# A change to a kernel

A Trainium2 kernel in Tile for eight cores. Each change is traced through the code before it is run; then its result is given, and at the end why.

## The inputs

From the reference program:

~~~python
D_MODEL = 1024
BATCH = 1
SEQ = 4096
DEPTH = 1
MIX_WIDTH = D_MODEL
A_WIDTH = MIX_WIDTH // 2
A_HEADS = 4
A_HEAD_DIM = A_WIDTH // A_HEADS
CHUNK = 128
CONV_K = 5
B_WIDTH = MIX_WIDTH - A_WIDTH
B_HEAD_DIM = 64
B_Q_HEADS = B_WIDTH // B_HEAD_DIM
B_KV_HEADS = 2
Q_PER_KV = B_Q_HEADS // B_KV_HEADS
WINDOW = 128
BLOCK = 128
N_BUCKETS = 32
MAX_DISTANCE = 128
EPS = 1e-6
NEG_INF = -1e30
IN_COLS = (2 * A_WIDTH + A_WIDTH + A_WIDTH + A_WIDTH + 4 * A_HEADS
           + B_WIDTH + 2 * B_KV_HEADS * B_HEAD_DIM + B_WIDTH)
kernel_name = 'hybrid_mlstm_swa_parallel_heads'
_drawn_inputs = setup_float32
def setup_float32(seed: int = 0) -> dict:
    key = jax.random.key(0)
    ks = jax.random.split(key, 12)
    f32 = jnp.float32
    x = jax.random.normal(ks[0], (BATCH, SEQ, D_MODEL), f32)
    norm_w = 1.0 + 0.02 * jax.random.normal(ks[1], (DEPTH, D_MODEL), f32)
    w_in = jax.random.normal(ks[2], (DEPTH, D_MODEL, IN_COLS), f32) * (D_MODEL ** -0.5)
    conv_w = jax.random.normal(ks[3], (DEPTH, CONV_K, 2 * A_WIDTH), f32) * (CONV_K ** -0.5)
    conv_b = 0.02 * jax.random.normal(ks[4], (DEPTH, 2 * A_WIDTH), f32)
    ig_b = 0.1 * jax.random.normal(ks[5], (DEPTH, 2 * A_HEADS), f32)
    fg_b = (jnp.tile(jnp.linspace(3.0, 6.0, A_HEADS, dtype=f32), 2)[None, :]
            + 0.1 * jax.random.normal(ks[6], (DEPTH, 2 * A_HEADS), f32))
    gate_b = jnp.concatenate([ig_b, fg_b], axis=-1)
    mhn_w = 1.0 + 0.02 * jax.random.normal(ks[7], (DEPTH, A_WIDTH), f32)
    sink = 0.5 * jax.random.normal(ks[8], (DEPTH, B_Q_HEADS), f32)
    rel_bias = 0.5 * jax.random.normal(ks[9], (N_BUCKETS, B_Q_HEADS), f32)
    w_out = jax.random.normal(ks[10], (DEPTH, MIX_WIDTH, D_MODEL), f32) * (MIX_WIDTH ** -0.5)
    final_norm_w = 1.0 + 0.02 * jax.random.normal(ks[11], (D_MODEL,), f32)
    return {'x': x, 'norm_w': norm_w, 'w_in': w_in, 'conv_w': conv_w, 'conv_b': conv_b,
            'gate_b': gate_b, 'mhn_w': mhn_w, 'sink': sink, 'rel_bias': rel_bias,
            'w_out': w_out, 'final_norm_w': final_norm_w}
def setup_float32(seed=0):
    import zlib
    import numpy as np
    out = dict(_drawn_inputs(seed))
    spreads = {}
    factors = {'norm_w': 3.337,
     'conv_b': 46.183,
     'mhn_w': 23.536,
     'sink': 64.0,
     'rel_bias': 3.081,
     'final_norm_w': 8.004}
    for name, (base, spread) in spreads.items():
        noise = np.random.default_rng([zlib.crc32(name.encode()), seed]).standard_normal(out[name].shape)
        drawn = base * np.exp(spread * noise) if base else spread * noise
        out[name] = jnp.asarray(drawn.astype(out[name].dtype))
    for name, factor in factors.items():
        out[name] = (out[name] * factor).astype(out[name].dtype)
    return out
def setup_inputs():
    return {k: jnp.asarray(v).astype(jnp.bfloat16) for k, v in setup_float32(0).items()}
~~~

## The kernel

This version passes the check below.

~~~python
import math
import ml_dtypes
import numpy as np
import concourse.bass as bass
import concourse.tile as tile
from concourse import mybir
from concourse.kernels.custom_comms.mesh import (
    tile_mesh_allgather_device,
    tile_mesh_alltoall_device,
)
F32 = mybir.dt.float32
BF = mybir.dt.bfloat16
AF = mybir.ActivationFunctionType
ALU = mybir.AluOpType
AX = mybir.AxisListType
GROUPS = [list(range(8))]
NEG = -1e30
EPS = 1e-6
LN2 = math.log(2.0)
LN_SCALE = -0.5 * math.log(128.0)
DBG = None
def input_shard_spec():
    return {}
def _bucket(rel):
    n = abs(rel)
    ret = 16 if rel > 0 else 0
    if n < 8:
        return ret + n
    starts = [8, 12, 16, 23, 32, 46, 64, 91]
    return ret + 7 + sum(1 for s in starts if n >= s)
def _consts():
    bf = np.zeros((128, 128 + 512 + 512 + 512 + 128), np.float32)
    bf[0, 1664:1792] = 1.0
    bf[64, 1664:1792] = 1.0
    bf[:, 0:128] = np.eye(128)
    s = np.arange(128)[:, None]
    t = np.arange(128)[None, :]
    bf[:, 128:640] = np.tile(np.where(s <= t, 0.0, NEG), (1, 4))
    bf[:, 640:1152] = np.tile(np.where(s >= t, 0.0, NEG), (1, 4))
    for d in range(512):
        rel = d - 255
        if d < 511 and abs(rel) <= 128:
            bf[_bucket(rel), 1152 + d] = 1.0
        else:
            bf[32, 1152 + d] = NEG
    f = np.zeros((128, 160), np.float32)
    f[:, 0:128] = np.eye(128)
    for p in range(128):
        half, q, r = p // 64, (p % 64) // 32, p % 32
        if r < 12:
            rep, h = r // 4, r % 4
            f[p, 128 + q * 4 + h] = 1.0
            if half == 0 and rep == 0:
                f[p, 136 + q * 4 + h] = 1.0
            f[p, 144] = -1.0 if rep >= 1 else 0.0
            f[p, 145] = -1.0 if rep >= 2 else 0.0
            f[p, 146 + (half * 8 + q * 4 + h) % 14] = 0.0
    g = np.zeros((128, 16), np.float32)
    for p in range(128):
        half, q, r = p // 64, (p % 64) // 32, p % 32
        if r < 12:
            g[p, half * 8 + q * 4 + r % 4] = 1.0
    f = np.concatenate([f[:, :146], g], axis=1)
    core = np.zeros((8, 128, 16), np.float32)
    for c in range(8):
        core[c, :, 0] = 1.0 if c > 0 else 0.0
        core[c, :, 1] = 1.0 if c < 7 else 0.0
        core[c, :, 2] = 0.0 if c > 0 else NEG
        core[c, :, 3] = 0.0 if c < 7 else NEG
        core[c, 0:32, 4 + c] = 1.0
        core[c, 32:64, 4 + 7 - c] = 1.0
        core[c, (c // 4) * 32 + c % 4, 12] = 1.0
        core[c, :, 13] = 1.0 if c < 4 else 0.0
        core[c, :, 14] = 0.0 if c < 4 else 1.0
    return bf.astype(ml_dtypes.bfloat16), f, core
def kernel(tc, ins, outs):
    nc = tc.nc
    cbf_np, cf_np, core_np = _consts()
    cbf_d = nc.inline_tensor(cbf_np, name="cbf")
    cf_d = nc.inline_tensor(cf_np, name="cf")
    core_d = nc.inline_tensor(core_np, name="corec")
    x = ins["x"][0]
    w_in = ins["w_in"][0]
    w_out = ins["w_out"][0]
    out = outs[0][0]
    import contextlib
    ET = mybir.EngineType
    es = contextlib.ExitStack()
    with es:
        cp = es.enter_context(tc.tile_pool(name="const", bufs=1, side="left"))
        pp = es.enter_context(tc.psum_pool(name="ps", bufs=1))
        dp = es.enter_context(tc.tile_pool(name="dr", bufs=1, space=bass.MemoryType.DRAM))
        e2s = contextlib.ExitStack()
        e2 = e2s.enter_context(tc.tile_pool(name="e2", bufs=1, side="left"))
        early = contextlib.ExitStack()
        ep = early.enter_context(tc.tile_pool(name="early", bufs=1, side="right"))
        es.enter_context(tc.manual_schedule(engines={ET.PE, ET.Activation, ET.DVE, ET.Pool}))
        NB = {"M": 4, "A": 2, "T": 1, "V": 1}
        def bank(shape, dt=F32, tag="M"):
            return pp.tile(shape, dt, tag=tag, name="bank" + tag, bufs=NB[tag])
        def dbg(name, ap):
            if DBG is None:
                return
            d = nc.dram_tensor(name, list(ap.shape), ap.dtype)
            nc.sync.dma_start(out=d[...], in_=ap)
            DBG[name] = 1
        clock = [0.0]
        def mm(out, lhsT, rhs, **kw):
            n = 1
            for d in rhs.shape[1:]:
                n *= d
            clock[0] += max(n, 56) / 1950.0
            return nc.tensor.matmul(out, lhsT, rhs, **kw)
        def tr(out, in_, idn):
            clock[0] += 0.066
            return nc.tensor.transpose(out, in_, idn)
        act = nc.scalar.activation
        vec = nc.vector
        flags = set()
        def need(flag):
            while flag not in flags:
                yield None
        def until(t):
            while clock[0] < t:
                yield None
        def run(streams, optional=()):
            st = [[g, tot, 0.0, False] for g, tot in streams]
            op = [[g, tot, 0.0, True] for g, tot in optional]
            while st:
                progressed = False
                for e in sorted(st + op, key=lambda e: e[2] / e[1]):
                    try:
                        c = next(e[0])
                    except StopIteration:
                        (op if e[3] else st).remove(e)
                        progressed = True
                        break
                    if c is not None:
                        e[2] += c
                        progressed = True
                        break
                if not progressed:
                    clock[0] += 0.5
        pid = nc.sync.partition_id()
        xs = cp.tile([128, 6, 1024], BF, name="xs")
        for i in range(4):
            nc.sync.dma_start(out=xs[:, 1 + i, :], in_=x[bass.ds(pid * 512 + i * 128, 128), :])
        cbf = cp.tile([128, 1792], BF, name="cbf_s")
        cf = cp.tile([128, 162], F32, name="cf_s")
        pc = cp.tile([128, 16], F32, name="pc_s")
        prow = ep.tile([128, 128], BF, name="prow")
        nc.vector.memset(prow[:], 0.0)
        gb = cp.tile([128, 16], BF, name="gb")
        sinkb = cp.tile([128, 8], BF, name="sinkb")
        rb = cp.tile([64, 8], BF, name="rb")
        vec.memset(rb[:], 0.0)
        vec.memset(rb[32:33, :], 1.0)
        mhnb = cp.tile([128, 512], BF, name="mhnb")
        fnwb = cp.tile([128, 1024], BF, name="fnwb")
        nc.scalar.dma_start(out=cbf[:, 0:128], in_=cbf_d[:, 0:128])
        warm = cp.tile([128, 1], F32, name="warm")
        vec.memset(warm[:], 1.0)
        act(out=warm[:], in_=warm[:], func=AF.Exp)
        nc.gpsimd.dma_start(out=prow[0:40, :], in_=ins["conv_w"][0].rearrange("j (c p) -> (j c) p", p=128))
        nc.gpsimd.dma_start(out=prow[40:48, :], in_=ins["conv_b"][0].rearrange("(c p) -> c p", p=128))
        nc.gpsimd.dma_start(out=prow[48:56, :], in_=ins["norm_w"][0].rearrange("(c p) -> c p", p=128))
        nc.gpsimd.dma_start(out=rb[0:32, :], in_=ins["rel_bias"][:, :])
        def wload(c0, name="w", pool=e2, n=512, bufs=4):
            t = pool.tile([128, 8, n], BF, name=name, bufs=bufs)
            nc.sync.dma_start(out=t[:], in_=w_in[:, c0:c0 + n].rearrange("(k p) c -> p k c", p=128))
            return t
        wv = wload(1024)
        nc.sync.dma_start(out=cbf[:, 1152:1792], in_=cbf_d[:, 1152:1792])
        nc.sync.dma_start(out=cf[:], in_=cf_d[:, :])
        nc.sync.dma_start(out=pc[:], in_=core_d[bass.ds(pid, 1), :, :].rearrange("a p k -> (a p) k"))
        wg = wload(2560, "wg", ep, 16, 1)
        nc.sync.dma_start(out=xs[:, 0, :], in_=x[bass.ds((pid * 512 + 3968) % 4096, 128), :])
        nc.sync.dma_start(out=xs[:, 5, :], in_=x[bass.ds((pid * 512 + 512) % 4096, 128), :])
        nc.sync.dma_start(out=gb[:], in_=ins["gate_b"][0:1, :].to_broadcast([128, 16]))
        nc.sync.dma_start(out=sinkb[:], in_=ins["sink"][0:1, :].to_broadcast([128, 8]))
        wkvb = wload(3088, "wkvb", e2, 256, 1)
        wqb = wload(2576)
        ident = cbf[:, 0:128]
        identf = cf[:, 0:128]
        lnsc = cp.tile([128, 3], F32, name="lnsc")
        vec.memset(lnsc[:, 0:1], LN_SCALE - LN2)
        vec.memset(lnsc[:, 1:2], LN_SCALE - 2 * LN2)
        vec.memset(lnsc[:, 2:3], -LN2)
        onesf = cp.tile([64, 128], F32, name="onesf")
        vec.memset(onesf[:], 1.0)
        mhalf = cp.tile([128, 4], F32, name="mhalf")
        vec.memset(mhalf[:], -0.5)
        WG = ep.tile([128, 8, 128], BF, name="WG")
        vec.memset(WG[:], 0.0)
        LT = cp.tile([128, 512], BF, name="LT")
        vec.memset(LT[64:128, :], 1.0)
        LTc = cp.tile([128, 4, 128], BF, name="LTc")
        vec.memset(LTc[64:128, :, :], 1.0)
        RB = cp.tile([128, 512], BF, name="RB")
        vec.memset(RB[0:64, :], 1.0)
        vaug = cp.tile([128, 4, 4, 130], BF, name="vaug")
        vec.memset(vaug[:, :, :, 128:130], 1.0)
        z1 = ep.tile([64, 2], F32, name="z1")
        vec.memset(z1[:, 0:1], 0.0)
        vec.memset(z1[:, 1:2], 1.0)
        mo = cp.tile([64, 9], F32, name="mo")
        vec.memset(mo[:], 0.0)
        pprow = bank([128, 64], BF)
        tr(pprow[:], prow[0:64, :], cbf[0:64, 0:64])
        pcol = cp.tile([128, 64], F32, name="pcol")
        vec.tensor_copy(pcol[:], pprow[:])
        prb = bank([8, 512])
        mm(prb[:], rb[:, 0:8], cbf[0:64, 1152:1664], start=True, stop=True)
        rbt = ep.tile([8, 512], BF, name="rbt")
        vec.tensor_copy(rbt[:], prb[:])
        tscr = dp.tile([8, 128, 512], BF, name="tscr")
        nc.sync.dma_start(out=tscr[:, :, :], in_=rbt[:].unsqueeze(1).to_broadcast([8, 128, 512]))
        wk = wload(512)
        Bm = cp.tile([128, 8, 384], BF, name="Bm")
        ta = tscr[:, :, :]
        nc.sync.dma_start(out=Bm[:], in_=bass.AP(ta.tensor, ta.offset + 127, [[511, 128], [65536, 8], [1, 384]]))
        wq = wload(0)
        nc.sync.dma_start(out=cbf[:, 128:1152], in_=cbf_d[:, 128:1152])
        nc.sync.dma_start(out=mhnb[:], in_=ins["mhn_w"][0:1, :].to_broadcast([128, 512]))
        nc.sync.dma_start(out=fnwb[:], in_=ins["final_norm_w"][:].unsqueeze(0).to_broadcast([128, 1024]))
        def rsqrt(dst, src, scale, eps):
            nc.gpsimd.tensor_scalar(out=dst, in0=src, scalar1=scale, scalar2=eps, op0=ALU.mult, op1=ALU.add)
            nc.gpsimd.tensor_tensor(out=dst, in0=dst, in1=mhalf[:, 0:dst.shape[1]], op=ALU.pow)
        ss = cp.tile([128, 6], F32, name="ss")
        rs = cp.tile([128, 6], F32, name="rs")
        hT = e2.tile([128, 8, 768], BF, name="hT")
        HM = 128
        hns = {}
        def norm_a(i):
            hn = ep.tile([128, 1024], BF, name="hn", bufs=4)
            hns[i] = hn
            act(out=hn[:], in_=xs[:, i, :], func=AF.Square, accum_out=ss[:, i:i + 1])
            rsqrt(rs[:, i:i + 1], ss[:, i:i + 1], 1.0 / 1024, EPS)
            if i == 0:
                vec.tensor_tensor(out=rs[:, 0:1], in0=rs[:, 0:1], in1=pc[:, 0:1], op=ALU.mult)
            if i == 5:
                vec.tensor_tensor(out=rs[:, 5:6], in0=rs[:, 5:6], in1=pc[:, 1:2], op=ALU.mult)
            vec.tensor_scalar(out=hn[:], in0=xs[:, i, :], scalar1=rs[:, i:i + 1], scalar2=None, op0=ALU.mult)
        def norm_b(i):
            pt = bank([128, 8, 128], BF, "A")
            for k in range(8):
                tr(pt[:, k, :], hns[i][:, k * 128:(k + 1) * 128], ident)
            vec.tensor_tensor(
                out=hT[:, :, i * 128:(i + 1) * 128], in0=pt[:],
                in1=pcol[:, 48:56].unsqueeze(2).to_broadcast([128, 8, 128]), op=ALU.mult)
        def vproj(c):
            pv = bank([128, 512])
            for k in range(8):
                mm(pv[:], hT[:, k, HM + c * 128:HM + (c + 1) * 128], wv[:, k, :], start=(k == 0), stop=(k == 7))
            act(out=vaug[:, c, :, 0:128], in_=pv[:].rearrange("p (h d) -> p h d", h=4), func=AF.Copy)
        norm_a(1)
        norm_a(2)
        norm_b(1)
        norm_a(3)
        norm_b(2)
        norm_a(4)
        norm_b(3)
        vproj(0)
        for half in range(2):
            for q in range(2):
                p0 = half * 64 + q * 32
                g0 = half * 8 + q * 4
                for r in range(3):
                    vec.tensor_copy(WG[:, :, p0 + r * 4:p0 + r * 4 + 4], wg[:, :, g0:g0 + 4])
        norm_b(4)
        norm_a(0)
        norm_a(5)
        gsel = cp.tile([128, 16], F32, name="gsel")
        vec.tensor_tensor(out=gsel[:], in0=gb[:], in1=cf[:, 146:162], op=ALU.mult)
        gbias = cp.tile([128, 1], F32, name="gbias")
        vec.tensor_reduce(out=gbias[:], in_=gsel[:], axis=AX.X, op=ALU.add)
        pg = bank([128, 512])
        for k in range(8):
            mm(pg[:], WG[:, k, :], hT[:, k, HM:HM + 512], start=(k == 0), stop=(k == 7))
        def rev(ap):
            return ap[:, ::-1]
        fv = ep.tile([128, 512], F32, name="fv")
        af = ep.tile([128, 512], F32, name="af")
        li = ep.tile([64, 512], F32, name="li")
        lf = ep.tile([64, 512], F32, name="lf")
        Fc = ep.tile([64, 512], F32, name="Fc")
        av = ep.tile([64, 512], F32, name="av")
        cm = ep.tile([64, 512], F32, name="cm")
        ab = cp.tile([64, 2], F32, name="ab")
        abg = cp.tile([64, 8, 2], F32, name="abg")
        def split3(outs_, v, n, tmp):
            t0 = ep.tile([64, n], BF, name="sp0" + tmp)
            e1 = ep.tile([64, n], F32, name="sp1" + tmp)
            t1 = ep.tile([64, n], BF, name="sp2" + tmp)
            c = n / 512.0
            vec.tensor_copy(t0[:], v)
            yield c
            vec.scalar_tensor_tensor(out=e1[:], in0=t0[:], scalar=cf[0:64, 144:145], in1=v, op0=ALU.mult, op1=ALU.add)
            yield c
            vec.tensor_copy(t1[:], e1[:])
            yield c
            for dst, a, b in outs_:
                vec.scalar_tensor_tensor(out=dst, in0=t1[a:b, :], scalar=cf[a:b, 145:146], in1=e1[a:b, :], op0=ALU.mult, op1=ALU.add)
                yield c
        vproj(1)
        act(out=fv[64:128, :], in_=pg[64:128, :], func=AF.Identity, bias=gbias[64:128, :])
        act(out=li[0:32, :], in_=pg[0:32, :], func=AF.Identity, bias=gbias[0:32, :])
        act(out=rev(li[32:64, :]), in_=pg[32:64, :], func=AF.Identity, bias=gbias[32:64, :])
        act(out=af[64:128, :], in_=fv[64:128, :], func=AF.Abs)
        act(out=af[64:128, :], in_=af[64:128, :], func=AF.Exp, scale=-1.0)
        act(out=af[64:128, :], in_=af[64:128, :], func=AF.Ln, bias=1.0)
        norm_b(0)
        norm_b(5)
        diag = ep.tile([128, 40, 128], BF, name="diag")
        for i in range(40):
            ii = (i % 5) * 8 + (4, 5, 6, 7, 0, 1, 2, 3)[i // 5]
            nc.gpsimd.tensor_scalar(out=diag[:, ii, :], in0=ident, scalar1=pcol[:, ii:ii + 1], scalar2=0.0, op0=ALU.mult, op1=ALU.add)
        vproj(2)
        vproj(3)
        Mx = cp.tile([64, 513], F32, name="Mx")
        Mv = Mx[:, 1:513]
        Mc = Mx[:, 0:512:128]
        Me = Mx[:, 128:513:128]
        ddb = cp.tile([128, 8], F32, name="ddb")
        dlb = cp.tile([128, 8, 8], F32, name="dlb")
        Wt = cp.tile([128, 4, 2, 4], F32, name="Wt")
        FL = cp.tile([128, 4, 2, 4], F32, name="FL")
        def gate_chain():
            vec.scalar_tensor_tensor(out=lf[0:32, :], in0=fv[64:96, :], scalar=0.0, in1=af[64:96, :], op0=ALU.min, op1=ALU.subtract)
            vec.scalar_tensor_tensor(out=rev(lf[32:64, :]), in0=fv[96:128, :], scalar=0.0, in1=af[96:128, :], op0=ALU.min, op1=ALU.subtract)
            yield 1
            vec.tensor_tensor_scan(out=Fc[:], data0=z1[:, 1:2].to_broadcast([64, 512]), data1=lf[:], initial=0.0, op0=ALU.mult, op1=ALU.add)
            yield 1
            vec.tensor_tensor(out=av[:], in0=li[:], in1=Fc[:], op=ALU.subtract)
            vec.tensor_copy(ab[:, 1:2], Fc[:, 511:512])
            yield 1
            vec.tensor_tensor_scan(out=cm[:], data0=av[:], data1=z1[:, 0:1].to_broadcast([64, 512]), initial=-3.0e38, op0=ALU.max, op1=ALU.add)
            vec.tensor_copy(ab[:, 0:1], cm[:, 511:512])
            tile_mesh_allgather_device(tc, abg[:], ab[:], "R p f -> S p R f", replica_groups=GROUPS)
            t0 = clock[0]
            yield 1
            yield from split3([(LT[0:32, :], 0, 32), (rev(LT[32:64, :]), 32, 64)], av[:], 512, "w")
            yield from until(t0 + 12)
            abo = cp.tile([64, 8, 2], F32, name="abo")
            vec.tensor_copy(abo[0:32, :, :], abg[0:32, :, :])
            vec.tensor_copy(abo[32:64, ::-1, :], abg[32:64, :, :])
            vec.tensor_tensor_scan(out=mo[:, 1:9], data0=abo[:, :, 0], data1=abo[:, :, 1], initial=0.0, op0=ALU.max, op1=ALU.add)
            mo2 = cp.tile([64, 8], F32, name="mo2")
            vec.tensor_tensor(out=mo2[:], in0=mo[:, 0:8], in1=pc[0:64, 4:12], op=ALU.mult)
            vec.tensor_reduce(out=Mx[:, 0:1], in_=mo2[:], axis=AX.X, op=ALU.add)
            vec.tensor_scalar(out=Mx[:, 1:513], in0=cm[:], scalar1=Mx[:, 0:1], scalar2=None, op0=ALU.max)
            yield 1
            dd = cp.tile([64, 8], F32, name="dd")
            vec.tensor_tensor(out=dd[:], in0=mo[:, 0:8], in1=abo[:, :, 1], op=ALU.add)
            vec.tensor_tensor(out=dd[:], in0=dd[:], in1=mo[:, 1:9], op=ALU.subtract)
            dl = cp.tile([64, 8], F32, name="dl")
            vec.tensor_tensor(out=dl[:, 0:4], in0=Mc, in1=Me, op=ALU.subtract)
            vec.tensor_scalar(out=dl[:, 4:8], in0=Mc, scalar1=-1.0, scalar2=Mx[:, 0:1], op0=ALU.mult, op1=ALU.add)
            act(out=dd[:], in_=dd[:], func=AF.Exp)
            act(out=dl[:], in_=dl[:], func=AF.Exp)
            yield 1
            TW = ep.tile([128, 512], F32, name="TW")
            for a, b in ((0, 32), (32, 64)):
                f = rev if a else (lambda t: t)
                vec.tensor_tensor(
                    out=f(TW[a:b, :]).rearrange("p (c t) -> p c t", c=4), in0=av[a:b, :].rearrange("p (c t) -> p c t", c=4),
                    in1=Me[a:b, :].unsqueeze(2).to_broadcast([32, 4, 128]), op=ALU.subtract)
                yield 1
                vec.tensor_tensor(out=f(TW[64 + a:64 + b, :]), in0=Fc[a:b, :], in1=Mv[a:b, :], op=ALU.add)
                yield 1
            vec.tensor_scalar(out=dd[:], in0=dd[:], scalar1=pc[0:64, 12:13], scalar2=None, op0=ALU.mult)
            dlm = cp.tile([64, 8, 8], F32, name="dlm")
            vec.tensor_tensor(
                out=dlm[:], in0=dl[:].unsqueeze(1).to_broadcast([64, 8, 8]),
                in1=cf[0:64, 136:144].unsqueeze(2).to_broadcast([64, 8, 8]), op=ALU.mult)
            yield 1
            ptw = bank([128, 4, 128])
            for c in range(4):
                tr(ptw[:, c, :], TW[:, c * 128:(c + 1) * 128], identf)
            pdl = bank([128, 72])
            mm(pdl[:, 0:64], onesf[:], dlm[:].rearrange("p a b -> p (a b)"), start=True, stop=True)
            mm(pdl[:, 64:72], onesf[:], dd[:], start=True, stop=True)
            pv4 = ptw[:].rearrange("p c (g r) -> p c g r", r=32)
            for q in range(2):
                act(out=Wt[:, :, q, :], in_=pv4[:, :, q, 0:4], func=AF.Exp, bias=lnsc[:, 0:1])
                act(out=FL[:, :, q, :], in_=pv4[:, :, 2 + q, 0:4], func=AF.Exp, scale=-1.0)
            vec.tensor_copy(dlb[:].rearrange("p a b -> p (a b)"), pdl[:, 0:64])
            vec.tensor_copy(ddb[:], pdl[:, 64:72])
            flags.add("weights")
            yield 2
            nM = ep.tile([64, 512], F32, name="nM")
            vec.tensor_scalar(out=nM[:], in0=Mv, scalar1=-1.0, scalar2=None, op0=ALU.mult)
            yield 1
            yield from split3([(RB[64:96, :], 0, 32), (rev(RB[96:128, :]), 32, 64)], nM[:], 512, "w")
            Mcs = cp.tile([64, 4], BF, name="Mcs")
            yield from split3([(Mcs[0:32, :], 0, 32), (rev(Mcs[32:64, :]), 32, 64)], Mc, 4, "c")
            vec.tensor_copy(LTc[0:64, :, :], Mcs[:].unsqueeze(2).to_broadcast([64, 4, 128]))
            flags.add("gates")
            yield 1
        kbT = cp.tile([128, 768], BF, name="kbT")
        vb = cp.tile([128, 6, 2, 64], BF, name="vb")
        qbT = cp.tile([128, 4, 512], BF, name="qbT")
        negt = cp.tile([128, 2, 128], BF, name="negt")
        sinkf = cp.tile([128, 8], F32, name="sinkf")
        nsink = cp.tile([128, 8], F32, name="nsink")
        def attn_proj():
            for half in range(2):
                pq = bank([128, 384])
                for k in range(8):
                    mm(pq[:], wkvb[:, k, 0:128], hT[:, k, half * 384:(half + 1) * 384], start=(k == 0), stop=(k == 7))
                act(out=kbT[:, half * 384:(half + 1) * 384], in_=pq[:], func=AF.Copy)
                yield 1.6
            for ct in range(4):
                pq = bank([128, 512])
                for k in range(8):
                    mm(pq[:], wqb[:, k, ct * 128:(ct + 1) * 128], hT[:, k, HM:HM + 512], start=(k == 0), stop=(k == 7))
                for e in range(2):
                    g, j = (2 * ct + e) // 4, (2 * ct + e) % 4
                    act(out=qbT[g * 64:(g + 1) * 64, j, :], in_=pq[e * 64:(e + 1) * 64, :], func=AF.Copy, scale=0.125)
                yield 2.1
            for i in range(6):
                pq = bank([128, 128])
                for k in range(8):
                    mm(pq[:], hT[:, k, i * 128:(i + 1) * 128], wkvb[:, k, 128:256], start=(k == 0), stop=(k == 7))
                vec.tensor_copy(vb[:, i, :, :], pq[:].rearrange("p (g d) -> p g d", g=2))
                yield 0.5
            for e in range(2):
                vec.tensor_copy(negt[:, e, :], pc[:, 2 + e:3 + e].to_broadcast([128, 128]))
            vec.tensor_scalar(out=sinkf[:], in0=sinkb[:], scalar1=LN2, scalar2=None, op0=ALU.add)
            vec.tensor_scalar(out=nsink[:], in0=sinkb[:], scalar1=-1.0, scalar2=None, op0=ALU.mult)
            yield 0.1
        chain = gate_chain()
        run([(attn_proj(), 14.2)], [(chain, 22)])
        qkT = cp.tile([128, 8, 512], BF, name="qkT")
        def conv(ct, pre):
            pcv = bank([128, 512])
            for j in range(5):
                mm(pcv[:], diag[:, j * 8 + ct, :], pre[:, j:j + 512], start=(j == 0), stop=False)
            mm(pcv[:], prow[:, :], ident[:, 40 + ct:41 + ct].to_broadcast([128, 512]), start=False, stop=True)
            th = ep.tile([128, 512], F32, name="thc", bufs=2)
            act(out=th[:], in_=pcv[:], func=AF.Tanh, scale=0.5)
            vec.scalar_tensor_tensor(out=qkT[:, ct, :], in0=th[:], scalar=1.0, in1=pcv[:], op0=ALU.add, op1=ALU.mult)
        def qk_proj():
            prev = None
            for ct in (4, 5, 6, 7, 0, 1, 2, 3):
                wt = wq if ct < 4 else wk
                w0 = (ct % 4) * 128
                pre = ep.tile([128, 516], BF, name="qkpre", bufs=3)
                for half in range(2):
                    pq = bank([128, 258])
                    for k in range(8):
                        mm(pq[:], wt[:, k, w0:w0 + 128], hT[:, k, 126 + half * 258:126 + (half + 1) * 258], start=(k == 0), stop=(k == 7))
                    act(out=pre[:, half * 258:(half + 1) * 258], in_=pq[:], func=AF.Copy)
                    yield 1.06
                if prev is not None:
                    conv(*prev)
                    if prev[0] == 7:
                        flags.add("kconv")
                    yield 1.56
                prev = (ct, pre)
            conv(*prev)
            yield 1.56
        wp = cp
        yb = cp.tile([128, 4, 512], BF, name="yb")
        def attention():
            live = {}
            blk = {}
            pts = {}
            for t in range(18):
                if t < 16:
                    b, j = t // 4, t % 4
                    if j == 0:
                        blk[b] = (wp.tile([128, 8], F32, name="nm", bufs=2), wp.tile([128, 8], F32, name="sm", bufs=2))
                    nm, sm = blk[b]
                    Ps = []
                    for g in range(2):
                        gs = slice(g * 64, (g + 1) * 64)
                        h = g * 4 + j
                        ps = bank([128, 384], F32, "A")
                        edge = b in (0, 3)
                        mm(ps[:], qbT[gs, j, b * 128:(b + 1) * 128], kbT[gs, b * 128:b * 128 + 384], start=True, stop=not edge)
                        if edge:
                            e0 = 0 if b == 0 else 256
                            mm(ps[:, e0:e0 + 128], cbf[gs, 1664:1792], negt[gs, 0 if b == 0 else 1, :], start=False, stop=True)
                        sb = wp.tile([128, 384], F32, name="sb", bufs=3)
                        vec.tensor_tensor_reduce(out=sb[:], in0=ps[:], in1=Bm[:, h, :], scale=-1.0, scalar=nsink[:, h:h + 1], op0=ALU.add, op1=ALU.min, accum_out=nm[:, h:h + 1])
                        P = wp.tile([128, 384], BF, name="P", bufs=4)
                        act(out=P[:], in_=sb[:], func=AF.Exp, bias=nm[:, h:h + 1], scale=-1.0, accum_out=sm[:, h:h + 1])
                        Ps.append(P)
                    live[t] = Ps
                yield 0.33
                if 1 <= t <= 16:
                    pT = bank([128, 2, 3, 128], BF, "T")
                    for g in range(2):
                        for kt in range(3):
                            tr(pT[:, g, kt, :], live[t - 1][g][:, kt * 128:(kt + 1) * 128], ident)
                    PTb = wp.tile([128, 2, 3, 128], BF, name="PTb", bufs=2)
                    if t % 3 == 0:
                        act(out=PTb[:], in_=pT[:], func=AF.Copy)
                    else:
                        vec.tensor_copy(PTb[:], pT[:])
                    pts[t - 1] = PTb
                yield 0.33
                if t >= 2:
                    b, j = (t - 2) // 4, (t - 2) % 4
                    if j == 0:
                        pv = bank([128, 8, 64], F32, "V")
                    for g in range(2):
                        for kt in range(3):
                            mm(pv[:, g * 4 + j, :], pts[t - 2][:, g, kt, :], vb[:, b + kt, g, :], start=(kt == 0), stop=(kt == 2))
                    if j == 3:
                        nm, sm = blk[b]
                        esk = wp.tile([128, 8], F32, name="esk", bufs=2)
                        vec.tensor_tensor(out=esk[:], in0=sinkf[:], in1=nm[:], op=ALU.add)
                        act(out=esk[:], in_=esk[:], func=AF.Exp)
                        rd = wp.tile([128, 8], F32, name="rd", bufs=2)
                        vec.scalar_tensor_tensor(out=rd[:], in0=sm[:], scalar=2.0, in1=esk[:], op0=ALU.mult, op1=ALU.add)
                        vec.reciprocal(out=rd[:], in_=rd[:])
                        vec.tensor_tensor(
                            out=yb[:, b, :].rearrange("p (h d) -> p h d", h=8), in0=pv[:],
                            in1=rd[:].unsqueeze(2).to_broadcast([128, 8, 64]), op=ALU.mult)
                        flags.add(("yb", b))
                yield 0.33
        kw = cp.tile([128, 2, 4, 4, 128], BF, name="kw")
        Lst = cp.tile([128, 8, 4, 130], BF, name="Lst")
        Cin = cp.tile([128, 8, 130], BF, name="Cin")
        Sst = cp.tile([128, 8, 130], BF, name="Sst")
        exch = []
        def states():
            vec.memset(Sst[:, :, 128:130], 0.0)
            yield from need("kconv")
            yield from need("weights")
            for hp in range(2):
                pk = bank([128, 2, 4, 128], BF)
                for hh in range(2):
                    for c in range(4):
                        tr(pk[:, hh, c, :], qkT[:, 4 + hp * 2 + hh, c * 128:(c + 1) * 128], ident)
                yield 0.5
                for hh in range(2):
                    for d in range(2):
                        h = hp * 2 + hh
                        vec.tensor_tensor(
                            out=kw[:, d, h, :, :], in0=pk[:, hh, :, :],
                            in1=Wt[:, :, d, h].unsqueeze(2).to_broadcast([128, 4, 128]), op=ALU.mult)
                    yield 0.5
            for h in range(4):
                for d in range(2):
                    hd = d * 4 + h
                    order = (0, 1, 2, 3) if d == 0 else (3, 2, 1, 0)
                    pu = [bank([128, 2, 256]) for _ in range(2)]
                    for i, c in enumerate(order):
                        mm(pu[i // 2][:, i % 2, 0:129], kw[:, d, h, c, :], vaug[:, c, h, 0:129], start=True, stop=True)
                    prev = None
                    for i, c in enumerate(order):
                        u = pu[i // 2][:, i % 2, 0:129]
                        dst = Sst[:, hd, 0:129] if i == 3 else Lst[:, hd, order[i + 1], 0:129]
                        if i == 0:
                            act(out=dst, in_=u, func=AF.Copy)
                        else:
                            vec.scalar_tensor_tensor(out=dst, in0=prev, scalar=dlb[:, hd, i:i + 1], in1=u, op0=ALU.mult, op1=ALU.add)
                        prev = dst
                    yield 0.6
            Sx = cp.tile([128, 8, 130], BF, name="Sx")
            tile_mesh_alltoall_device(tc, Sx[:], Sst[:], replica_groups=GROUPS)
            exch.append((Sx, clock[0] + 11))
            yield 0.1
        attn = attention()
        run([(qk_proj(), 29.5), (chain, 10), (states(), 12)], [(attn, 16.0)])
        early.close()
        wo = wload(1536)
        wz = wload(2048)
        wzb = wload(3344)
        wt_o = []
        for half in range(2):
            t = cp.tile([128, 8, 512], BF, name="wout%d" % half)
            nc.sync.dma_start(out=t[:], in_=w_out[:, half * 512:(half + 1) * 512].rearrange("(k p) c -> p k c", p=128))
            wt_o.append(t)
        mp = es.enter_context(tc.tile_pool(name="mid", bufs=1, side="right", reuse_waits="tile"))
        to = mp.tile([128, 4, 512], BF, name="to")
        sza = mp.tile([128, 4, 512], BF, name="sza")
        szb = mp.tile([128, 4, 512], BF, name="szb")
        PT = mp.tile([128, 8, 512], BF, name="PT")
        qsl = mp.tile([128, 8, 512], BF, name="qsl")
        def gates_out():
            vec.tensor_scalar(out=mhnb[:], in0=mhnb[:], scalar1=0.5, scalar2=None, op0=ALU.mult)
            for wt, dst in ((wo, to), (wz, sza), (wzb, szb)):
                for c in range(4):
                    pz = bank([128, 512])
                    for k in range(8):
                        mm(pz[:], hT[:, k, HM + c * 128:HM + (c + 1) * 128], wt[:, k, :], start=(k == 0), stop=(k == 7))
                    if dst is to:
                        act(out=to[:, c, :], in_=pz[:], func=AF.Tanh, scale=0.5)
                    else:
                        th = mp.tile([128, 512], F32, name="th", bufs=2)
                        act(out=th[:], in_=pz[:], func=AF.Tanh, scale=0.5)
                        vec.scalar_tensor_tensor(out=dst[:, c, :], in0=th[:], scalar=1.0, in1=pz[:], op0=ALU.add, op1=ALU.mult)
                        if dst is sza:
                            nc.gpsimd.tensor_tensor(out=sza[:, c, :], in0=sza[:, c, :], in1=mhnb[:], op=ALU.mult)
                    yield 2.1
        def scan():
            Sx, t0 = exch[0]
            yield from until(t0)
            G = mp.tile([128, 9, 130], F32, name="G")
            vec.memset(G[:, 0, :], 0.0)
            vec.tensor_scalar(out=G[:, 1:9, :], in0=Sx[:], scalar1=pc[:, 13:14], scalar2=None, op0=ALU.mult)
            vec.scalar_tensor_tensor(out=G[:, 1:9, :], in0=Sx[:, ::-1, :], scalar=pc[:, 14:15], in1=G[:, 1:9, :], op0=ALU.mult, op1=ALU.add)
            yield 1
            for i in range(7):
                vec.scalar_tensor_tensor(out=G[:, i + 1, :], in0=G[:, i, :], scalar=ddb[:, i:i + 1], in1=G[:, i + 1, :], op0=ALU.mult, op1=ALU.add)
                yield 0.5
            Cs = mp.tile([128, 8, 130], BF, name="Cs")
            vec.tensor_scalar(out=Cs[:], in0=G[:, 0:8, :], scalar1=pc[:, 13:14], scalar2=None, op0=ALU.mult)
            vec.scalar_tensor_tensor(out=Cs[:], in0=G[:, 7::-1, :], scalar=pc[:, 14:15], in1=Cs[:], op0=ALU.mult, op1=ALU.add)
            tile_mesh_alltoall_device(tc, Cin[:], Cs[:], replica_groups=GROUPS)
            exch.append(clock[0] + 11)
            yield 0.5
        def decays():
            def rt(hd):
                t = mp.tile([128, 512], BF, name="RT", bufs=2)
                vec.tensor_scalar(out=t[:], in0=RB[:], scalar1=cf[:, 128 + hd:129 + hd], scalar2=None, op0=ALU.mult)
                return t
            order = [(h, d) for h in range(4) for d in range(2)]
            nxt = rt(0)
            late = []
            for n, (h, d) in enumerate(order):
                hd = d * 4 + h
                if d == 0:
                    pqk = bank([128, 512])
                    for c in range(4):
                        mm(pqk[:, c * 128:(c + 1) * 128], qkT[:, 4 + h, c * 128:(c + 1) * 128], qkT[:, h, c * 128:(c + 1) * 128], start=True, stop=True)
                    qk = mp.tile([128, 512], BF, name="qk", bufs=2)
                    act(out=qk[:], in_=pqk[:], func=AF.Copy)
                RT = nxt
                pe = bank([128, 512])
                mm(pe[:], ident, cbf[:, 128 + d * 512:640 + d * 512], start=True, stop=False, skip_group_check=True)
                for c in range(4):
                    sl = slice(c * 128, (c + 1) * 128)
                    mm(pe[:, sl], LT[:, sl], RT[:, sl], start=False, stop=True, skip_group_check=True)
                E = mp.tile([128, 512], BF, name="E", bufs=2)
                act(out=E[:], in_=pe[:], func=AF.Exp, bias=lnsc[:, 1:2])
                for f in late:
                    f()
                late = []
                if n < 7:
                    h1, d1 = order[n + 1]
                    nxt = rt(d1 * 4 + h1)
                yield 0.7
                pl = bank([128, 512])
                for c in range(4):
                    sl = slice(c * 128, (c + 1) * 128)
                    mm(pl[:, sl], LTc[:, c, :], RT[:, sl], start=True, stop=True)
                El = mp.tile([128, 512], BF, name="El", bufs=2)
                act(out=El[:], in_=pl[:], func=AF.Exp, bias=lnsc[:, 2:3])
                vec.tensor_tensor(out=PT[:, hd, :], in0=E[:], in1=qk[:], op=ALU.mult)
                late.append(lambda El=El, hd=hd, h=h: vec.tensor_tensor(out=qsl[:, hd, :], in0=El[:], in1=qkT[:, h, :], op=ALU.mult))
                yield 0.4
            for f in late:
                f()
            flags.add("decays")
        def merge(b):
            for hd in range(8):
                i = b if hd < 4 else 3 - b
                if i:
                    t = Lst[:, hd, b, 0:129]
                    vec.scalar_tensor_tensor(out=t, in0=Cin[:, hd, 0:129], scalar=dlb[:, hd, 4 + i:5 + i], in1=t, op0=ALU.mult, op1=ALU.add)
                    if hd % 2:
                        yield 0.3
        yas = {}
        def mlstm():
            yield from need("decays")
            while len(exch) < 2:
                yield None
            yield from until(exch[1])
            for b in range(4):
                yield from merge(b)
                nmr = []
                den = mp.tile([128, 2, 4], F32, name="den", bufs=2)
                for d in range(2):
                    for hp in range(2):
                        pn = bank([128, 2, 256], F32, "M" if hp else "A")
                        for hh in range(2):
                            h = hp * 2 + hh
                            hd = d * 4 + h
                            o = pn[:, hh, 0:129]
                            first = b == (0 if d == 0 else 3)
                            st = Cin[:, hd, 0:129] if first else Lst[:, hd, b, 0:129]
                            mm(o, PT[:, hd, b * 128:(b + 1) * 128], vaug[:, b, h, 0:129], start=True, stop=False)
                            mm(o, qsl[:, hd, b * 128:(b + 1) * 128], st, start=False, stop=True)
                        vec.tensor_copy(den[:, d, hp * 2:hp * 2 + 2], pn[:, :, 128])
                        nmr.append(pn)
                    yield 0.6
                rden = mp.tile([128, 2, 4], F32, name="rden", bufs=2)
                vec.scalar_tensor_tensor(out=den[:], in0=den[:], scalar=-1.0, in1=den[:], op0=ALU.mult, op1=ALU.max)
                vec.tensor_tensor(out=den[:], in0=den[:], in1=FL[:, b, :, :], op=ALU.max)
                vec.reciprocal(out=rden[:], in_=den[:])
                hs = mp.tile([128, 4, 128], BF, name="hs", bufs=2)
                for h in range(4):
                    tf = mp.tile([128, 128], F32, name="tf", bufs=2)
                    act(out=tf[:], in_=nmr[h // 2][:, h % 2, 0:128], func=AF.Copy, scale=rden[:, 0, h:h + 1])
                    vec.scalar_tensor_tensor(out=hs[:, h, :], in0=nmr[2 + h // 2][:, h % 2, 0:128], scalar=rden[:, 1, h:h + 1], in1=tf[:], op0=ALU.mult, op1=ALU.add)
                yield 0.6
                h2 = mp.tile([128, 4, 128], BF, name="h2", bufs=2)
                vec.scalar_tensor_tensor(out=h2[:].rearrange("p h d -> p (h d)"), in0=to[:, b, :], scalar=1.0, in1=hs[:].rearrange("p h d -> p (h d)"), op0=ALU.add, op1=ALU.mult)
                sq = mp.tile([128, 4], F32, name="sq", bufs=2)
                for h in range(4):
                    jk = mp.tile([128, 128], BF, name="jk", bufs=2)
                    act(out=jk[:], in_=h2[:, h, :], func=AF.Square, accum_out=sq[:, h:h + 1])
                rh = mp.tile([128, 4], F32, name="rh", bufs=2)
                rsqrt(rh[:], sq[:], 1.0 / 128, 4.0 * EPS)
                yield 0.6
                vec.tensor_tensor(out=h2[:], in0=h2[:], in1=rh[:].unsqueeze(2).to_broadcast([128, 4, 128]), op=ALU.mult)
                ya = mp.tile([128, 512], BF, name="ya", bufs=2)
                vec.tensor_tensor(out=ya[:], in0=h2[:].rearrange("p h d -> p (h d)"), in1=sza[:, b, :], op=ALU.mult)
                yas[b] = ya
                flags.add(("ya", b))
                yield 0.6
        def outputs():
            for b in range(4):
                yield from need(("ya", b))
                vec.tensor_tensor(out=yb[:, b, :], in0=yb[:, b, :], in1=szb[:, b, :], op=ALU.mult)
                py = bank([128, 8, 128], BF, "T")
                for k in range(4):
                    tr(py[:, 4 + k, :], yb[:, b, k * 128:(k + 1) * 128], ident)
                yield 0.3
                for k in range(4):
                    tr(py[:, k, :], yas[b][:, k * 128:(k + 1) * 128], ident)
                yT = wp2.tile([128, 8, 128], BF, name="yT")
                act(out=yT[:], in_=py[:], func=AF.Copy)
                yield 0.3
                r = wp2.tile([128, 1024], F32, name="r")
                fs = wp2.tile([128, 1], F32, name="fs")
                for half in range(2):
                    po = bank([128, 512], F32, ("V", "M")[half])
                    for k in range(8):
                        mm(po[:], yT[:, k, :], wt_o[half][:, k, :], start=(k == 0), stop=(k == 7))
                    vec.tensor_tensor(out=r[:, half * 512:(half + 1) * 512], in0=po[:], in1=xs[:, 1 + b, half * 512:(half + 1) * 512], op=ALU.add)
                    yield 2.1
                mine = wp2.tile([128, 1024], BF, name="mine")
                act(out=mine[:], in_=r[:], func=AF.Square, accum_out=fs[:])
                fr = wp2.tile([128, 1], F32, name="fr")
                rsqrt(fr[:], fs[:], 1.0 / 1024, EPS)
                yield 0.2
                vec.scalar_tensor_tensor(out=mine[:], in0=r[:], scalar=fr[:], in1=fnwb[:], op0=ALU.mult, op1=ALU.mult)
                every = lp.tile([128, 8, 1024], BF, name="every", bufs=2)
                tile_mesh_allgather_device(tc, every[:], mine[:], "R p f -> S p R f", replica_groups=GROUPS)
                nc.sync.dma_start(
                    out=out[:, :].rearrange("(r b p) f -> b p r f", r=8, b=4)[b], in_=every[:])
                yield 0.2
        ml = mlstm()
        run([(gates_out(), 25.2), (attn, 14.0), (decays(), 8.8), (scan(), 10.0)], [(ml, 20.0)])
        e2s.close()
        lp = es.enter_context(tc.tile_pool(name="late", bufs=1, side="left", reuse_waits="tile"))
        wp2 = es.enter_context(tc.tile_pool(name="work", bufs=2, side="left", reuse_waits="tile"))
        run([(ml, 14.0), (outputs(), 20.0)])
~~~

## The check

Each version is built for the chip and then run in the instruction-level simulator with its race detector on. The run must end, and the outputs must be finite and agree with the reference within bounds. A version can fail by a data race, a semaphore race, a deadlock, NaN or inf, wrong values, a read of memory that it has not written, or a refusal by the build. The simulator fills memory that was never written with NaN and refuses most reads of bytes that still belong to an earlier tile. Tile gives a tile its slot at its first write; tiles of one tag take their slots in the order in which the code first writes them, while other ready work may be reordered; a deadlock over slots is found when the kernel is built.

## Change 1, to the kernel above

~~~diff
--- before.py
+++ after.py
@@ -209,20 +209,6 @@
         tr(pprow[:], prow[0:64, :], cbf[0:64, 0:64])
         pcol = cp.tile([128, 64], F32, name="pcol")
         vec.tensor_copy(pcol[:], pprow[:])
-        prb = bank([8, 512])
-        mm(prb[:], rb[:, 0:8], cbf[0:64, 1152:1664], start=True, stop=True)
-        rbt = ep.tile([8, 512], BF, name="rbt")
-        vec.tensor_copy(rbt[:], prb[:])
-        tscr = dp.tile([8, 128, 512], BF, name="tscr")
-        nc.sync.dma_start(out=tscr[:, :, :], in_=rbt[:].unsqueeze(1).to_broadcast([8, 128, 512]))
-        wk = wload(512)
-        Bm = cp.tile([128, 8, 384], BF, name="Bm")
-        ta = tscr[:, :, :]
-        nc.sync.dma_start(out=Bm[:], in_=bass.AP(ta.tensor, ta.offset + 127, [[511, 128], [65536, 8], [1, 384]]))
-        wq = wload(0)
-        nc.sync.dma_start(out=cbf[:, 128:1152], in_=cbf_d[:, 128:1152])
-        nc.sync.dma_start(out=mhnb[:], in_=ins["mhn_w"][0:1, :].to_broadcast([128, 512]))
-        nc.sync.dma_start(out=fnwb[:], in_=ins["final_norm_w"][:].unsqueeze(0).to_broadcast([128, 1024]))
         def rsqrt(dst, src, scale, eps):
             nc.gpsimd.tensor_scalar(out=dst, in0=src, scalar1=scale, scalar2=eps, op0=ALU.mult, op1=ALU.add)
             nc.gpsimd.tensor_tensor(out=dst, in0=dst, in1=mhalf[:, 0:dst.shape[1]], op=ALU.pow)
@@ -253,6 +239,11 @@
             for k in range(8):
                 mm(pv[:], hT[:, k, HM + c * 128:HM + (c + 1) * 128], wv[:, k, :], start=(k == 0), stop=(k == 7))
             act(out=vaug[:, c, :, 0:128], in_=pv[:].rearrange("p (h d) -> p h d", h=4), func=AF.Copy)
+        diag = ep.tile([128, 40, 128], BF, name="diag")
+        def diags(a, b):
+            for i in range(a, b):
+                ii = (i % 5) * 8 + (4, 5, 6, 7, 0, 1, 2, 3)[i // 5]
+                nc.gpsimd.tensor_scalar(out=diag[:, ii, :], in0=ident, scalar1=pcol[:, ii:ii + 1], scalar2=0.0, op0=ALU.mult, op1=ALU.add)
         norm_a(1)
         norm_a(2)
         norm_b(1)
@@ -260,7 +251,22 @@
         norm_b(2)
         norm_a(4)
         norm_b(3)
+        diags(0, 20)
         vproj(0)
+        prb = bank([8, 512])
+        mm(prb[:], rb[:, 0:8], cbf[0:64, 1152:1664], start=True, stop=True)
+        rbt = ep.tile([8, 512], BF, name="rbt")
+        vec.tensor_copy(rbt[:], prb[:])
+        tscr = dp.tile([8, 128, 512], BF, name="tscr")
+        nc.sync.dma_start(out=tscr[:, :, :], in_=rbt[:].unsqueeze(1).to_broadcast([8, 128, 512]))
+        wk = wload(512)
+        Bm = cp.tile([128, 8, 384], BF, name="Bm")
+        ta = tscr[:, :, :]
+        nc.sync.dma_start(out=Bm[:], in_=bass.AP(ta.tensor, ta.offset + 127, [[511, 128], [65536, 8], [1, 384]]))
+        wq = wload(0)
+        nc.sync.dma_start(out=cbf[:, 128:1152], in_=cbf_d[:, 128:1152])
+        nc.sync.dma_start(out=mhnb[:], in_=ins["mhn_w"][0:1, :].to_broadcast([128, 512]))
+        nc.sync.dma_start(out=fnwb[:], in_=ins["final_norm_w"][:].unsqueeze(0).to_broadcast([128, 1024]))
         for half in range(2):
             for q in range(2):
                 p0 = half * 64 + q * 32
@@ -270,6 +276,7 @@
         norm_b(4)
         norm_a(0)
         norm_a(5)
+        diags(20, 40)
         gsel = cp.tile([128, 16], F32, name="gsel")
         vec.tensor_tensor(out=gsel[:], in0=gb[:], in1=cf[:, 146:162], op=ALU.mult)
         gbias = cp.tile([128, 1], F32, name="gbias")
@@ -311,10 +318,6 @@
         act(out=af[64:128, :], in_=af[64:128, :], func=AF.Ln, bias=1.0)
         norm_b(0)
         norm_b(5)
-        diag = ep.tile([128, 40, 128], BF, name="diag")
-        for i in range(40):
-            ii = (i % 5) * 8 + (4, 5, 6, 7, 0, 1, 2, 3)[i // 5]
-            nc.gpsimd.tensor_scalar(out=diag[:, ii, :], in0=ident, scalar1=pcol[:, ii:ii + 1], scalar2=0.0, op0=ALU.mult, op1=ALU.add)
         vproj(2)
         vproj(3)
         Mx = cp.tile([64, 513], F32, name="Mx")
@@ -340,7 +343,7 @@
             t0 = clock[0]
             yield 1
             yield from split3([(LT[0:32, :], 0, 32), (rev(LT[32:64, :]), 32, 64)], av[:], 512, "w")
-            yield from until(t0 + 12)
+            yield from until(t0 + 10)
             abo = cp.tile([64, 8, 2], F32, name="abo")
             vec.tensor_copy(abo[0:32, :, :], abg[0:32, :, :])
             vec.tensor_copy(abo[32:64, ::-1, :], abg[32:64, :, :])
@@ -430,7 +433,7 @@
             vec.tensor_scalar(out=nsink[:], in0=sinkb[:], scalar1=-1.0, scalar2=None, op0=ALU.mult)
             yield 0.1
         chain = gate_chain()
-        run([(attn_proj(), 14.2)], [(chain, 22)])
+        run([(attn_proj(), 14.2)], [(chain, 6)])
         qkT = cp.tile([128, 8, 512], BF, name="qkT")
         def conv(ct, pre):
             pcv = bank([128, 512])
@@ -565,7 +568,7 @@
             exch.append((Sx, clock[0] + 11))
             yield 0.1
         attn = attention()
-        run([(qk_proj(), 29.5), (chain, 10), (states(), 12)], [(attn, 16.0)])
+        run([(qk_proj(), 29.5), (chain, 6), (states(), 8)], [(attn, 18.0)])
         early.close()
         wo = wload(1536)
         wz = wload(2048)
@@ -747,8 +750,8 @@
                     out=out[:, :].rearrange("(r b p) f -> b p r f", r=8, b=4)[b], in_=every[:])
                 yield 0.2
         ml = mlstm()
-        run([(gates_out(), 25.2), (attn, 14.0), (decays(), 8.8), (scan(), 10.0)], [(ml, 20.0)])
+        run([(gates_out(), 25.2), (attn, 9.0), (decays(), 6.0), (scan(), 2.0), (ml, 9.0)])
         e2s.close()
         lp = es.enter_context(tc.tile_pool(name="late", bufs=1, side="left", reuse_waits="tile"))
         wp2 = es.enter_context(tc.tile_pool(name="work", bufs=2, side="left", reuse_waits="tile"))
-        run([(ml, 14.0), (outputs(), 20.0)])
+        run([(outputs(), 20.0)])
~~~

### Trace

1. The hunks, in order.
   - Setup: the `prb`/`rbt`/`tscr`/`Bm` block and the DMAs `wk`, `wq`, `cbf[:, 128:1152]`, `mhnb`, `fnwb` leave the place after `pcol`.
   - `diag` (pool `ep`, [128, 40, 128] BF) is allocated earlier and built by `diags(a, b)` on Pool.
   - `diags(0, 20)` goes before `vproj(0)`; the moved block goes after it (one bank of tag "M", tag "w" loads).
   - `diags(20, 40)` follows `norm_a(5)`; the old loop goes.
   - `until(t0 + 12)` becomes `until(t0 + 10)`.
   - Run 1: weight of `chain` 22 to 6.
   - Run 2: `chain` 10 to 6, `states` 12 to 8, `attn` 16 to 18.
   - Run 3: weights of `attn`, `decays`, `scan` change; `ml` moves from optional to required. Tags "A", "M", `ya`, `den`, `hs`, `h2`.
   - Run 4: `ml` is dropped, leaving only `outputs()`.

2. Moved setup block. `mm(prb[:], rb[:, 0:8], cbf[0:64, 1152:1664], ...)` reads `rb` (memsets, then the `rel_bias` DMA) and `cbf[:, 1152:1792]`, both issued earlier. `rbt`, `tscr` and `Bm` keep their order. Could `wk`, `wq` or `Bm` be read before the load is traced? `Bm` is first read in `attention()`, `wk`/`wq` in `qk_proj()`, `cbf[:, 128:1152]` in `decays()`, `mhnb` in `gates_out()`, all later. Tag "w" is still written as `wv`, `wqb`, `wk`, `wq`: four slots for four tiles. `wo` is the fifth and reuses `wv`, whose last reader is `vproj(3)`. Closed.

3. `diags`. Indices: i=0 gives 4, i=5 gives 5, i=19 gives 4*8+7=39, i=20 gives 0, i=39 gives 4*8+3=35. All 40 columns are covered once. Operands are `ident` and `pcol` in SBUF, legal for Pool. `pcol` is written by `vec.tensor_copy(pcol[:], pprow[:])` before the first call. Could Pool wait in a circle? The Pool queue is FIFO; the `rsqrt` of `norm_a(0)` now follows 20 diag operations, and these need only `ident` and `pcol`, whose producers do not wait on Pool. Only delay results.

4. `until(t0 + 10)` against the gather. `abo` copies read `abg`, which the gather writes. `clock` is a Python number that places instructions; the wait itself comes from Tile's dependency on `abg`. The inside of the collective is not printed. The order of the collectives is unchanged: gather, two all-to-alls, output gathers.

5. Run 1 by hand. `attn_proj` yields 3.2+8.4+3.0+0.1=14.7, ratio 1.035 at the end. `chain` with weight 6 must reach a ratio of at least that, so it takes 7 units: four one-unit steps, then three yields of `split3`. Nothing in `attn_proj` reads chain results.

6. Run 2 by hand. `qk_proj` yields 16*1.06+8*1.56=29.44 (ratio 0.998). `attn` yields 54*0.33=17.82 (ratio 0.99). `chain` has 2 units of `split3` left, then 1, 1, 4 and 1 before the step that sets "weights", so that step is taken at 9/6=1.5. Does `attn` therefore end inside run 2? It has no `need`, and its ratio never reaches 1.0, so it is drained before `chain` passes 1.0. `states()` then starts at ratio 0 and runs without interruption to 7.9/8. Its `pk` and `pu` banks are read before any other stream takes an "M" bank. `chain` is required here, so "gates" is reached and `early.close()` is safe.

7. PSUM in run 3. Question: `mlstm` holds both "A" banks (`pn` with hp=0 for d=0 and d=1) over a yield; would an attention `ps` bank of tag "A" be asked for in between? By step 6 `attn` is already exhausted, so `next` on it raises StopIteration at once. The "M" banks: `mlstm` holds two, and `gates_out` and `decays` take theirs one at a time and read them within the same step; with four banks two remain. No circle here.

8. Order in run 3. `ml` waits on `need("decays")`, on `len(exch) < 2` and on `until(exch[1])`. `decays` and `scan` are required streams, and idle passes add 0.5 to `clock`. So the Python loop ends, and since `ml` is now in `streams`, `while st` ends only after `mlstm` has traced b=0, 1, 2 and 3 completely.

9. What does `mlstm` leave for `outputs()`? Per block: `ya = mp.tile([128, 512], BF, name="ya", bufs=2)`, written by `vec.tensor_tensor(out=ya[:], ...)`, kept in `yas[b]`. The only reader is `tr(py[:, k, :], yas[b][:, k * 128:(k + 1) * 128], ident)` in `outputs()`. That generator is created in `run([(outputs(), 20.0)])`, after run 3.
   - b=0: `ya` takes slot 0.
   - b=1: `ya` takes slot 1.
   - b=2: both slots hold tiles whose readers are still to come; the write waits for the transposes of `yas[0]`.
   - b=3: would need the slot of `yas[1]`.

10. Can the transposes of `yas[0]` run while the DVE waits at b=2? PE, Activation, DVE and Pool are listed in `tc.manual_schedule(engines=...)`, so their instructions keep the traced order. On DVE, after the write of `ya` for b=2 come `merge(3)`, the `den` and `hs` operations of b=3, and then the first `vec.tensor_tensor(out=yb[:, b, :], ...)` of `outputs()`. On PE the transposes of `yas[0]` come after the b=3 matmuls, and after `tr(py[:, 4 + k, :], yb[:, b, ...], ident)`, which reads that very `yb`. The Trainium skill's PSUM page states that the VectorE queue is strict FIFO and that matmuls start and complete in program order, so neither side can pass. The circle: DVE `ya`(2) waits for PE `tr` of `yas[0]`; that stands behind PE `tr` of `yb[0]`; that needs the DVE multiply behind `ya`(2).

11. Could the earlier layout meet the same limit? There `ml` was optional in run 3, so the run could stop without it, and `(ml, 14.0), (outputs(), 20.0)` interleaved the rest, letting `outputs` consume a block between writes. The change removes that interleaving while `bufs=2` stays. Other per-block tiles (`den`, `rden`, `hs`, `h2`, `sq`, `rh`) are read inside `mlstm` and rotate normally.

12. Remaining place: `e2s.close()` followed by `lp` and `wp2`. They take the space of `hT` and the weights, whose readers are all in run 3 or before. `mlstm` uses only `mp` and `cp`. No earlier failure arises.

13. Weighing. The moved setup code, the `diag` split and the first two runs close. The `ya` slots do not: four tiles over two slots, with every reader traced after the fourth write. This holds on any interleaving of run 3, because `outputs()` does not exist until it ends. A cycle over slots is found when the kernel is built, so the forecast is a deadlock at the first write of `ya` for b=2.

Verdict before the run: it deadlocks (chance of passing: 3 in 100).

### Result

The version deadlocked.

~~~text
concourse.bass_interp.DeadlockException: Deadlock detected!
Tile ya_2040 (needed by I-2041, InstTensorTensor from kernel.py::716) is waiting for a slot of tag 'ya' (without tag= or offset=, a tile's tag is its name) of pool 'mid' (bufs=2); all of that tag's slots are held by ya_1906, ya_1973.
If the tiles on a line above must be live at the same time, raise bufs= for their tag or give some of them another tag.
Core 0, ins I-2042, InstTensorScalarPtr from kernel.py::668 deadlocked waiting for instruction I-2041, InstTensorTensor from kernel.py::716 to start in instruction I-2042
Core 0, ins I-2043, InstTensorScalarPtr from kernel.py::668 deadlocked waiting for instruction I-2042, InstTensorScalarPtr from kernel.py::668 to start in instruction I-2043
Core 0, ins I-2044, InstTensorScalarPtr from kernel.py::668 deadlocked waiting for instruction I-2043, InstTensorScalarPtr from kernel.py::668 to start in instruction I-2044
Core 0, ins I-2049, InstMatmult from kernel.py::113 deadlocked waiting for instruction I-2042, InstTensorScalarPtr from kernel.py::668 to complete in instruction I-2049
Core 0, ins I-2050, InstMatmult from kernel.py::113 deadlocked waiting for instruction I-2049, InstMatmult from kernel.py::113 to start in instruction I-2050
Core 0, ins I-2051, InstMatmult from kernel.py::113 deadlocked waiting for instruction I-2043, InstTensorScalarPtr from kernel.py::668 to complete in instruction I-2051
Core 0, ins I-2051, InstMatmult from kernel.py::113 deadlocked waiting for instruction I-2049, InstMatmult from kernel.py::113 to start in instruction I-2051
Core 0, ins I-2052, InstTensorCopy from kernels/tile_own_61276a8cba9
~~~

## Trying a fix

Steps 9 and 10 found this fault: ya_1906 and ya_1973 are blocks 0 and 1, ya_2040 is block 2, and I-2041 is its product write. Four results must stay live, so each goes into its own row of `to`, already consumed by `h2`.

~~~diff
--- before.py
+++ after.py
@@ -669,5 +669,4 @@
                     if hd % 2:
                         yield 0.3
-        yas = {}
         def mlstm():
             yield from need("decays")
@@ -713,7 +712,5 @@
                 yield 0.6
                 vec.tensor_tensor(out=h2[:], in0=h2[:], in1=rh[:].unsqueeze(2).to_broadcast([128, 4, 128]), op=ALU.mult)
-                ya = mp.tile([128, 512], BF, name="ya", bufs=2)
-                vec.tensor_tensor(out=ya[:], in0=h2[:].rearrange("p h d -> p (h d)"), in1=sza[:, b, :], op=ALU.mult)
-                yas[b] = ya
+                vec.tensor_tensor(out=to[:, b, :], in0=h2[:].rearrange("p h d -> p (h d)"), in1=sza[:, b, :], op=ALU.mult)
                 flags.add(("ya", b))
                 yield 0.6
@@ -727,5 +724,5 @@
                 yield 0.3
                 for k in range(4):
-                    tr(py[:, k, :], yas[b][:, k * 128:(k + 1) * 128], ident)
+                    tr(py[:, k, :], to[:, b, k * 128:(k + 1) * 128], ident)
                 yT = wp2.tile([128, 8, 128], BF, name="yT")
                 act(out=yT[:], in_=py[:], func=AF.Copy)
~~~

No slot is needed for the four results, and each row of `to` is overwritten only after its one reader on the same queue. The second all-to-all is traced at ratio 2.25, after `gates_out` ends at 1.0, so no late tanh overwrites a result. Space falls by 2 KiB, while `bufs=4` would add 2 KiB to roughly 207.5 KiB. What remains is a fault hidden in the last run; a pass is likely. Chance of passing: 90 in 100.

The patched version passed the check.

The pass confirms that the four results need no `ya` slots once they lie in rows of `to`. It does not confirm the hand-counted 207.5 KiB, and the patched version was not run on a chip. The patch cures the fault and keeps the whole change. The overwrite of a row needs no new wait for another engine, since `h2` has read that row earlier on the same DVE queue. Making `ml` optional again and adding it to the last `run` would also mend it, but takes back part of the change.

## Why change 1 failed

The rule is the stated one: a tile takes its slot at its first write, and a slot held by a tile with readers to come is not free. Every reader is traced after the fourth write, and the manual schedule keeps the traced order on DVE and PE. The reads that would free a slot therefore stand behind work that waits for the blocked write, so the live tiles may not outnumber `bufs=2`. In the kernel before the change, `ml` was optional in run 3, and `run([(ml, 14.0), (outputs(), 20.0)])` could place a block's transposes between later writes.

On a chip. The build stops while the instructions are being ordered, so no program exists and nothing reaches a chip.

The trace in hindsight. The forecast was right. Steps 9 and 10 decided it.

Step 12 is false in "`mlstm` uses only `mp` and `cp`": it also takes `pn = bank([128, 2, 256], F32, "M" if hp else "A")` from the PSUM pool `pp`. The step's finding stands.

Step 3 is false where it says of `ident` and `pcol` that their "producers do not wait on Pool". `pcol` comes from `prow`, which is loaded by `nc.gpsimd.dma_start`. Those DMAs are issued earlier on the Pool queue than the diag operations, so there is still no circle.

The recounts hold: 14.7, 29.44, 17.82, 9/6, 7.9, and the `diag` indices 4, 5, 39, 0 and 35. Step 10's circle is valid, but the message shows PE blocked sooner, at I-2049, likely a b=3 matmul behind `merge(3)`. Step 4 rightly left the collective's inside open. The failing build settles nothing there; the patched version passed the simulator with that change kept.

To carry over. When a change finishes a producer stream before its consumer is traced, under a manual schedule, count the tiles of each tag handed between them against `bufs`, and check whether the consumer's engine can reach the releasing reads.
